# A change to a kernel

A Trainium2 kernel in Tile. Each change is traced through the code before it is run; then its result is given, and at the end why.

## The inputs

From the reference program:

~~~python
D_MODEL = 1024
BATCH = 1
SEQ = 256
DEPTH = 2
HEAD_DIM = 64
ROPE_THETA = 10000.0
NORM_EPS = 1e-6
Q_BLOCK = 128
NEG_INF = -1e30
FORCE_SELECT = 1e9
NSA_HEADS = 8
NSA_KV_GROUPS = 2
NSA_HEADS_PER_GROUP = NSA_HEADS // NSA_KV_GROUPS
NSA_CMP_LEN = 32
NSA_CMP_STRIDE = 16
NSA_SEL_LEN = 64
NSA_SEL_TOPK = 16
NSA_WINDOW = 512
NSA_BRANCHES = 3
MOBA_HEADS = 8
MOBA_BLOCK = 256
MOBA_TOPK = 3
MEM_LEN = 256
MEM_HEADS = 4
RET_HEADS = 4
RET_QK_DIM = D_MODEL // RET_HEADS
RET_V_DIM = 2 * D_MODEL // RET_HEADS
RET_CHUNK = 128
NSA_Q_W = NSA_HEADS * HEAD_DIM
NSA_KV_W = NSA_KV_GROUPS * HEAD_DIM
MOBA_W = MOBA_HEADS * HEAD_DIM
MEM_W = MEM_HEADS * HEAD_DIM
RET_QK_W = RET_HEADS * RET_QK_DIM
RET_V_W = RET_HEADS * RET_V_DIM
EVEN_SPLITS = (NSA_Q_W, NSA_KV_W, NSA_KV_W, NSA_KV_W, NSA_KV_W, NSA_KV_W, NSA_KV_W,
               NSA_BRANCHES * NSA_HEADS, NSA_Q_W,
               MOBA_W, MOBA_W, MOBA_W, MOBA_W,
               MEM_W, MEM_W)
def setup_inputs(seed: int = 0) -> dict:
    key = jax.random.key(seed)
    ks = jax.random.split(key, 24)
    def nrm(k, shape, scale):
        return jax.random.normal(k, shape, jnp.float32) * scale
    def gain(k):
        return 1.0 + nrm(k, (D_MODEL,), 0.02)
    x = nrm(ks[0], (BATCH, SEQ, D_MODEL), 1.0)
    mem = nrm(ks[1], (BATCH, MEM_LEN, D_MODEL), 1.0)
    positions = jnp.broadcast_to(jnp.arange(SEQ, dtype=jnp.int32)[None, :], (BATCH, SEQ))
    cmp_in = NSA_CMP_LEN * HEAD_DIM
    return {
        'x': x,
        'mem': mem,
        'positions': positions,
        'l0_norm_g': gain(ks[2]),
        'l0_w_in': nrm(ks[3], (D_MODEL, EVEN_IN_W), D_MODEL ** -0.5),
        'l0_nsa_gate_b': nrm(ks[4], (NSA_BRANCHES * NSA_HEADS,), 0.1),
        'l0_cmp_pe_k': nrm(ks[5], (NSA_CMP_LEN, HEAD_DIM), 0.1),
        'l0_cmp_w1_k': nrm(ks[6], (NSA_CMP_LEN, HEAD_DIM, HEAD_DIM), cmp_in ** -0.5),
        'l0_cmp_w2_k': nrm(ks[7], (HEAD_DIM, HEAD_DIM), HEAD_DIM ** -0.5),
        'l0_cmp_pe_v': nrm(ks[8], (NSA_CMP_LEN, HEAD_DIM), 0.1),
        'l0_cmp_w1_v': nrm(ks[9], (NSA_CMP_LEN, HEAD_DIM, HEAD_DIM), cmp_in ** -0.5),
        'l0_cmp_w2_v': nrm(ks[10], (HEAD_DIM, HEAD_DIM), HEAD_DIM ** -0.5),
        'l0_w_mem_kv': nrm(ks[11], (D_MODEL, 2 * MEM_W), D_MODEL ** -0.5),
        'l0_w_out': nrm(ks[12], (EVEN_OUT_W, D_MODEL), EVEN_OUT_W ** -0.5),
        'l1_norm_g': gain(ks[13]),
        'l1_w_in': nrm(ks[14], (D_MODEL, ODD_IN_W), D_MODEL ** -0.5),
        'l1_w_mem_kv': nrm(ks[15], (D_MODEL, 2 * MEM_W), D_MODEL ** -0.5),
        'l1_w_out': nrm(ks[16], (ODD_OUT_W, D_MODEL), ODD_OUT_W ** -0.5),
        'mem_norm_g': gain(ks[17]),
        'final_norm_g': gain(ks[18]),
    }
def setup_inputs(seed=0):
    import zlib
    import numpy as np
    out = dict(_drawn_inputs(seed))
    spreads = {}
    factors = {'l0_norm_g': 8.0,
     'l0_nsa_gate_b': 8.0,
     'l0_cmp_pe_k': 8.0,
     'l0_cmp_pe_v': 4.818,
     'l1_norm_g': 2.733,
     'l1_w_mem_kv': 3.138,
     'mem_norm_g': 8.0,
     'final_norm_g': 2.912}
    for name, (base, spread) in spreads.items():
        noise = np.random.default_rng([zlib.crc32(name.encode()), seed]).standard_normal(out[name].shape)
        drawn = base * np.exp(spread * noise) if base else spread * noise
        out[name] = jnp.asarray(drawn.astype(out[name].dtype))
    for name, factor in factors.items():
        out[name] = (out[name] * factor).astype(out[name].dtype)
    return out
~~~

## The kernel

This version passes the check below. Parts that the changes do not touch are left out, as marked.

~~~python
from collections import deque
from contextlib import ExitStack
import numpy as np
import concourse.bass as bass
import concourse.tile as tile
from concourse import mybir
from concourse._compat import with_exitstack
F32 = mybir.dt.float32
F32R = mybir.dt.float32r
I32 = mybir.dt.int32
AF = mybir.ActivationFunctionType
ALU = mybir.AluOpType
AX = mybir.AxisListType
P = 128
T = 256
D = 1024
KT = 8
# ... lines 18 to 31 stand in the diff
LARGE = 20480
C1 = 6.28125
C2 = 0.0019350051879882812
C3 = 2 * np.pi - C1 - C2
C_ID = 0
C_CAUSAL = 128
C_CMP = 512
C_TMASK = 542
# ... lines 40 to 44 left out
V_GATE = 16
V_PEK = 40
V_PEV = 72
V_END = 104
@with_exitstack
def trunk(
# ... lines 51 to 54 left out
    xtok: bass.AP,
# ... lines 56 to 65 left out
    w280: bass.AP,
    wout: bass.AP,
    out: bass.AP,
):
# ... lines 70 to 72 left out
    V, S, G, PE = nc.vector, nc.scalar, nc.gpsimd, nc.tensor
    count, turns = [0], [0]
    early = {}
    def tl(tag, shape, bufs=1, dt=F32):
        if tag in early:
            return early.pop(tag)
        count[0] += 1
        return sb.tile(shape, dt, tag=tag, bufs=bufs, name=f"{tag}_{count[0]}")
    def bank(tag):
        count[0] += 1
        if tag == "s":
            turns[0] += 1
            tag = f"s{turns[0] % 2}"
        return pp.tile([P, 512], F32, tag=tag, bufs=BANKS[tag], name=f"{tag}_{count[0]}")
    def load(t, src):
        nc.sync.dma_start(t, src)
        return t
    def after(ins, *others):
        for other in others:
            tc.add_manual_dep(ins.ins, other.ins.name,
                              mybir.DependencyInfo(mybir.DependencyClass.Sync, mybir.DependencyReason.DATA), reason="pair")
    def side_by_side(todo, *others):
        for i, (out, lhs, rhs, start, stop) in enumerate(todo):
# ... lines 96 to 102 stand in the diff
            pass
    def rsqrt_steps(y, v, n):
        i1 = tl("rs_i", [P, 16], 2, I32)[:, :n]
        t = tl("rs_t", [P, 16], 2)[:, :n]
        V.tensor_scalar(i1, v.bitcast(I32), 1, None, op0=ALU.logical_shift_right)
        V.tensor_scalar(y.bitcast(I32), i1, -1.0, 1597463007.0, op0=ALU.mult, op1=ALU.add)
        for _ in range(3):
            V.tensor_tensor(t, y, y, ALU.mult)
            V.scalar_tensor_tensor(t, t, -0.5, v, op0=ALU.mult, op1=ALU.mult)
            V.scalar_tensor_tensor(y, t, 1.5, y, op0=ALU.add, op1=ALU.mult)
            yield
    def split(raw, cols):
        hi = tl("whi", [P, 1024], NB, F32R)[:, :cols]
        lo = tl("wlo", [P, 1024], NB, F32R)[:, :cols]
# ... lines 117 to 131 stand in the diff
    def finish():
        while halves:
# ... lines 134 to 145 stand in the diff
        for tasks in (first, active):
            for task in list(tasks):
                if next(task, True):
                    tasks.remove(task)
            while tasks is first and waiting and waiting[0][0] <= made:
                first.append(waiting.popleft()[1])
                next(first[-1])
    def is_free(tag):
        return free.get(tag, 0) <= slot[0] and not (crowded and tag == "tr")
    def take(n=1, tags=FREE[:4]):
        while sum(is_free(tag) for tag in tags) < n:
            yield
        got = [tag for tag in tags if is_free(tag)][:n]
        for tag in got:
            free[tag] = 1 << 30
        return got
    def give(*tags):
        for tag in tags:
            free[tag] = slot[0] + 1
    def drive(stage, every=1):
        for i, _ in enumerate(stage):
            if i % every == 0:
                turn()
    def drain(n=0):
        while len(waiting) + len(active) + len(first) > n:
# ... lines 171 to 176 stand in the diff
        made.update(names)
    def mm3(ps, lh, ll, rh, rl, start, stop, shared=False):
        PE.matmul(ps, lh, rh, start=start, stop=False, skip_group_check=shared)
        PE.matmul(ps, lh, rl, start=False, stop=False, skip_group_check=shared)
        return PE.matmul(ps, ll, rh, start=False, stop=stop, skip_group_check=shared)
    def project(lhs, cols=512, tags=("pj", "pj")):
        hi, lo = lhs
        ps = [bank(tag) for tag in tags]
        for k0 in range(0, KT, 2):
            wh, wl = unit()
            for tok in range(2):
                yield
                for j in range(2):
                    kt = k0 + j
                    ts = slice(tok * P, (tok + 1) * P)
                    cs = slice(j * cols, (j + 1) * cols)
                    mm3(ps[tok][:, :cols], hi[:, kt, ts], lo[:, kt, ts], wh[:, cs], wl[:, cs], kt == 0, kt == KT - 1)
                finish()
        return [p[:, :cols] for p in ps]
    def turned_unit(ps, lhs, wh, wl, kts, cts):
        hi, lo = lhs
        for ct in cts:
            for j, kt in enumerate(kts):
# ... lines 200 to 207 stand in the diff
                yield
                turned_unit(ps, lhs, wh, wl, (kt, kt + 1), range(2 * half, 2 * half + 2))
                finish()
        return ps
    def project_mem(lhs):
        hi, lo = lhs
        ps = [bank("pj") for _ in range(2)]
        for k0 in range(0, KT, 2):
            wh, wl = unit()
            yield
            turned_unit(ps, lhs, wh, wl, (k0, k0 + 1), range(2))
            finish()
            yield
            for tok in range(2):
                for j in range(2):
                    kt = k0 + j
                    ts = slice(tok * P, (tok + 1) * P)
                    c = slice(j * 512 + 256, j * 512 + 512)
                    mm3(ps[1][:, tok * T : (tok + 1) * T], hi[:, kt, ts], lo[:, kt, ts], wh[:, c], wl[:, c],
                        kt == 0 and tok == 0, kt == KT - 1, True)
        return ps
    def now(stage):
        while True:
            slot[0] += 1
# ... lines 232 to 235 left out
    def spread(col, dst):
        b = bank("tr")
        for tok in range(2):
            PE.matmul(b[:, tok * P : (tok + 1) * P], col[:, tok : tok + 1].to_broadcast([P, P]), ident,
                      start=True, stop=True)
        V.tensor_copy(dst, b[:, :T])
    def transposes(blocks, tag="t"):
        b = bank(tag)
        for i, a in enumerate(blocks):
            PE.transpose(b[:, i * P : (i + 1) * P], a, ident)
        return b[:, : P * len(blocks)]
    def rotate(ps, cos, sin, heads, half):
        n = heads * 2 * half
        shp = [P, heads, 2, half]
        pv = ps.rearrange("p (h two d) -> p h two d", h=heads, two=2)
        a = tl("rot_a", [P, 512], 2)[:, :n]
        b = tl("rot_b", [P, 512])[:, :n]
        cb = cos.unsqueeze(1).unsqueeze(1).to_broadcast(shp)
        sbr = sin.unsqueeze(1).to_broadcast(shp)
        V.tensor_tensor(a.rearrange("p (h two d) -> p h two d", h=heads, two=2), pv, cb, ALU.mult)
        V.tensor_tensor(b.rearrange("p (h two d) -> p h two d", h=heads, two=2), pv[:, :, ::-1, :], sbr, ALU.mult)
        V.tensor_tensor(a, a, b, ALU.add)
        return a
    def gain_cast(raw, g, hi, k0, kts):
        for kt in kts:
            S.activation(hi[:, kt], raw[:, kt - k0], AF.Copy, scale=g[:, kt : kt + 1])
    def gain_low(raw, g, hi, lo, k0, kts):
        for kt in kts:
            V.scalar_tensor_tensor(lo[:, kt], raw[:, kt - k0], g[:, kt : kt + 1], hi[:, kt].bitcast(F32),
                                   op0=ALU.mult, op1=ALU.subtract)
    seed = tl("seed", [P, 1])
    V.memset(seed, 0.0)
    vect = tl("vec", [P, V_END])
    posi = tl("pos", [P, 2], 1, I32)
    cpak = tl("cst", [P, (LARGE - BASE) // 4])[:, :C_END]
# ... lines 271 to 277 stand in the diff
    xraw, wraw = [], []
    for q in range(4):
        if q % 2 == 0:
            xraw.append(tl("raw", [P, 1024], NRAW).rearrange("p (k t) -> p k t", k=4))
        wraw.append(tl("raw", [P, 1024], NRAW))
    held = {}
    for tag, shape, bufs, dt in (
        ("whi", [P, 1024], NB, F32R), ("wlo", [P, 1024], NB, F32R), ("y", [P, 2, 4, T], 2, F32R), ("pt", [P, 2, 512], 2, F32),
        ("ym", [P, 2, 2, T], 1, F32R), ("s2", [P, 2, T], NS, F32), ("rot_a", [P, 512], 2, F32), ("rot_b", [P, 512], 1, F32),
        ("tmp2", [P, 512], 3, F32), ("yf", [P, T], 2, I32), ("rb", [P, T], 2, F32), ("rbm", [P, T], 1, F32),
        ("ctr", [P, T], 1, F32), ("str", [P, 2, T], 1, F32), ("vcr", [P, 2, 2, 64], 1, F32),
    ):
        held[tag] = tl(tag, shape, bufs, dt)
    early.update(held)
    posr = tl("yf", [P, T], 2, I32)
    with tc.manual_schedule(engines={mybir.EngineType.SP, mybir.EngineType.Activation}):
        nc.scalar.dma_start(vect, vec)
        load(wraw[0][:, 0:512], w512[2][:, 0:512])
        for k in range(2):
            nc.scalar.dma_start(xraw[0][:, k : k + 1], xT[:, k : k + 1])
        load(wraw[0][:, 512:1024], w512[2][:, 512:1024])
        S.activation(seed, seed, AF.Sin)
        for q in range(1, 4):
            load(xraw[q // 2][:, 2 * (q % 2) : 2 * (q % 2) + 2], xT[:, 2 * q : 2 * q + 2])
            load(wraw[q], w512[2 + q // 2][:, (q % 2) * 1024 : (q % 2 + 1) * 1024])
# ... lines 303 to 314 stand in the diff
            gain_low(xraw[q // 2], vect[:, V_G0 : V_G0 + 8], xh, xl, 4 * (q // 2), range(2 * q, 2 * q + 2))
            for j in range(2):
                wh, wl = split(wraw[q][:, j * 512 : (j + 1) * 512], 512)
                kt = 2 * q + j
# ... lines 319 to 326 stand in the diff
        for tok in range(2):
            S.activation(rows[tok], rows[tok], AF.Square, accum_out=ss[:, tok : tok + 1])
            yield
        V.tensor_scalar(ss, ss, 1.0 / width, EPS, op0=ALU.mult, op1=ALU.add)
        yield from rsqrt_steps(rstd, ss, 2)
    names = ["nz", "ksw", "nq", "e0", "m0", "mz", "mq", "mk", "mv", "e1", "m1",
             "rq0", "rk0", "rv0", "rz0", "rv1", "rz1", "rq1", "rk1", "rv2", "rz2", "rv3", "rz3"]
    W = {n: 2 * i for i, n in enumerate(names)}
# ... lines 335 to 407 stand in the diff
        yield
        for i, z in enumerate(zs):
            sz = szT[:, 2 * i : 2 * i + 2]
            V.scalar_tensor_tensor(sz, sz, 1.0, z, op0=ALU.add, op1=ALU.mult)
    def scaled(ps, rb, scale, dst):
        V.scalar_tensor_tensor(dst, ps.rearrange("p (k t) -> p k t", k=2), scale,
                               rb.unsqueeze(1).to_broadcast([P, 2, T]), op0=ALU.mult, op1=ALU.mult)
    szn = tl("v4", [P, 4, T], NV)
    def heads(ps, name, dst):
        for tok in range(2):
# ... lines 418 to 425 stand in the diff
            S.copy(dst[:, :, tok * P : (tok + 1) * P], b.rearrange("p (k t) -> p k t", t=P))
            give(tag)
    SPAN = (slice(0, P), slice(P, 3 * P))
    HALF = (slice(0, T), slice(T, 2 * T))
    def softmax_scale(p, sm, spans, gate, on_scalar):
        V.reciprocal(sm, sm)
        if gate is not None:
            V.tensor_tensor(sm, sm, gate().rearrange("p a h -> p h a"), ALU.mult)
        for hh in range(2):
            for tok, a in enumerate(spans):
                if 2 * hh + tok == on_scalar:
                    S.activation(p[:, hh, a], p[:, hh, a], AF.Copy, scale=sm[:, hh, tok : tok + 1])
                else:
                    V.tensor_scalar(p[:, hh, a], p[:, hh, a], sm[:, hh, tok : tok + 1], None, op0=ALU.mult)
    def couple(jobs, causal, products, close, name, need=None):
        spans, cols, blocks = (SPAN, 384, range(3)) if causal else (HALF, 512, (0, 2, 1, 3))
        tags = yield from take(4, FREE)
        ss, todo = [], []
        for i, (q, k, gate) in enumerate(jobs):
            ss.append([bank(tag) for tag in tags[2 * i : 2 * i + 2]])
            for tok, a in enumerate(spans):
                for hh in range(2):
                    rows = slice(64 * hh, 64 * hh + 64)
                    todo.append((ss[i][hh][:, a], q[rows, tok * P : (tok + 1) * P], k[rows, : a.stop - a.start], True, True))
        side_by_side(todo)
        yield
        ps, ms, ns, pts = [[None] * 2 for _ in range(4)]
        def maxima(i):
# ... lines 454 to 456 left out
            for hh in range(2):
                if causal:
                    for tok, a in enumerate(spans):
                        V.tensor_tensor_reduce(ps[i][:, hh, a], ss[i][hh][:, a],
                                               cpak[:, C_CAUSAL + a.start : C_CAUSAL + a.stop], -1.0, 3e38,
                                               ALU.add, ALU.min, ms[i][:, hh, tok : tok + 1])
                else:
                    V.tensor_reduce(ms[i][:, hh], ss[i][hh].rearrange("p (a k) -> p a k", a=2), AX.X, ALU.max, negate=True)
            if causal:
                give(*tags[2 * i : 2 * i + 2])
        def exponentials(i):
            for hh in range(2):
                for tok, a in enumerate(spans):
                    src = ps[i][:, hh, a] if causal else ss[i][hh][:, a]
                    S.activation(ps[i][:, hh, a], src, AF.Exp, bias=ms[i][:, hh, tok : tok + 1],
                                 scale=-1.0 if causal else 1.0, accum_out=ns[i][:, hh, tok : tok + 1])
            if not causal:
                give(*tags[2 * i : 2 * i + 2])
        def scale(i):
            softmax_scale(ps[i], ns[i], spans, jobs[i][2], 0 if jobs[i][2] is None and causal else 3)
        def turned(i):
            held = yield from take(2, FREE)
            return [(tag, transposes([ps[i][:, hh, b * P : (b + 1) * P] for b in blocks], tag)) for hh, tag in enumerate(held)]
        def copies(i, held):
            pts[i] = tl("pt", [P, 2, 512], 2)
            for hh, (tag, b) in enumerate(held):
                got = S.copy(pts[i][:, hh, :cols], b)
                give(tag)
# ... lines 485 to 490 left out
        while need is not None and "gates" not in made:
            yield
        exponentials(1)
        scale(0)
# ... lines 495 to 497 left out
        scale(1)
# ... lines 499 to 504 left out
        while need is not None and need not in made:
            yield
        tag, = yield from take(1, ("o",))
        o = bank(tag)
        side_by_side(products(o, pts), got)
        made.add(name)
# ... lines 511 to 515 left out
    def gated(o, szT, y, kts):
        n = (kts.stop - kts.start) * T
        yf = tl("tmp2", [P, 512], 3)[:, :n].rearrange("p (k t) -> p k t", t=T)
        V.tensor_tensor(yf, o[:, :n].rearrange("p (k t) -> p k t", t=T), szT[:, kts], ALU.mult)
        give("o")
        yield
        S.copy(y[:, 0, kts], yf)
        yield
        V.tensor_tensor(y[:, 1, kts], yf, y[:, 0, kts].bitcast(F32), ALU.subtract)
    def mem_keys(ps, rstd, rb, kT, v):
        scaled(ps[0], rb, 1.0, kT)
        for tok in range(2):
            S.activation(v[:, tok], ps[1][:, tok * T : (tok + 1) * T], AF.Copy, scale=rstd[:, tok : tok + 1])
    def mem_attention(eqT, kT, v, szT, y, name=None):
        def products(o, pts):
            return [(o[hh * 64 : hh * 64 + 64, pr * T : pr * T + T], v[:, kt, (2 * pr + hh) * 64 : (2 * pr + hh + 1) * 64],
                     pts[pr][:, hh, kt * T : (kt + 1) * T], kt == 0, kt == 1)
                    for pr in range(2) for kt in range(2) for hh in range(2)]
        yield from couple([(eqT[:, pr], kT[:, pr], None) for pr in range(2)], False, products,
                          lambda o: making(gated(o, szT, y, slice(0, 2)), "Ym"), name)
    kT = vsw = qT = gates = kcBD = vcR = pcT = yn = eqT = szm = mh = ml = rstdm = rbm = memk = memv = ym = szb = mq = mk = mvt = yb = k1 = v1m = None
    def sparse_keys(ps):
        nonlocal kT, vsw
# ... lines 539 to 546 stand in the diff
                    yield
                rs.append(rotate(ps[tok][:, :256], tabs["k"][0][:, tok], tabs["k"][1][:, tok], 4, 32))
                S.activation(vsw[:, tok], ps[tok][:, 256:], AF.Copy, scale=rstd0[:, tok : tok + 1])
            give("s0", "s1")
            yield
            yield
            tag, = yield from take()
            b = transposes([rs[tok][:, i * P : (i + 1) * P] for i in range(2) for tok in range(2)], tag)
            yield
            S.copy(kT, b.rearrange("p (k t) -> p k t", k=2))
# ... lines 557 to 564 stand in the diff
        qT = tl("v4", [P, 4, T], NV)
        active.append(making(heads(ps, "q", qT), "qT"))
    def compress():
        nonlocal gates, kcBD, vcR
        ps = yield from project((xh, xl), 280, ("pj", "t"))
        gates = tl("gates", [P, 2, 24])
        kcBD = tl("kcbd", [P, 30])
        G.memset(kcBD, 0.0)
        vcR = tl("vcr", [P, 2, 2, 64])
# ... lines 574 to 608 stand in the diff
            pe = vect[:, (V_PEK, V_PEV)[i] : (V_PEK, V_PEV)[i] + 32].rearrange("p (b l) -> p b l", b=2)
            for l2 in range(2):
                for g in range(2):
                    gs = slice(g * 64, (g + 1) * 64)
                    win = b[gs, i * T + l2 : i * T + T]
                    src = bass.AP(tensor=win.tensor, offset=win.offset, ap=[list(win.ap[0]), [2, 16], [16, 15]])
                    got = V.tensor_tensor(blk[l2 * 64 : (l2 + 1) * 64, :, g, :], src,
# ... lines 616 to 622 stand in the diff
        side_by_side([(hb[64 * i : 64 * i + 64, :30], w1t[i][:, lp], blks[i][:, lp].rearrange("p g n -> p (g n)"),
                       lp == 0, lp == 15) for lp in range(16) for i in range(2)], got)
        yield
        h = tl("hid", [P, 30])
        S.activation(h, hb[:, :30], AF.Exp, scale=-1.0)
        yield
        V.tensor_scalar(h, h, 1.0, None, op0=ALU.add)
        V.reciprocal(h, h)
# ... lines 631 to 634 left out
        PE.matmul(hb[:64, 64:94], w2t[:64, 0:64], h[:64], start=True, stop=True)
        for g in range(2):
            PE.matmul(hb[:, 128 + g * 64 : 192 + g * 64], srep[:, g].rearrange("p a b -> p (a b)"),
                      w2t[64:, 64:128], start=True, stop=True)
        yield
        for g in range(2):
            S.copy(kcBD[g * 64 : (g + 1) * 64, g * 15 : (g + 1) * 15], hb[:64, 64 + g * 15 : 79 + g * 15])
        for a in range(4):
            rows = slice(32 * a, 32 * a + 15)
            S.copy(vcR[rows, a // 2, a % 2], hb[rows, 128 + 64 * (a % 2) : 192 + 64 * (a % 2)])
        give("o")
        while "qT" not in made:
            yield
        yield from compressed_scores()
    def compressed_scores():
        nonlocal pcT
        tag, = yield from take()
        s = bank(tag)
        for tok in range(2):
            for pr in range(4):
                c = (tok * 4 + pr) * 30
                PE.matmul(s[:, c : c + 30], qT[:, pr, tok * P : (tok + 1) * P], kcBD, start=True, stop=True)
        pc = tl("tmp2", [P, 512], 3).rearrange("p (a h n) -> p a h n", a=2, h=8)
        G.memset(pc, 0.0)
        yield
        sc = tl("sc", [P, 2, 8, 15])
        V.tensor_tensor(sc, s[:, :240].rearrange("p (a h n) -> p a h n", a=2, h=8),
                        cpak[:, C_CMP : C_CMP + 30].rearrange("p (a n) -> p a n", a=2).unsqueeze(2)
                        .to_broadcast([P, 2, 8, 15]), ALU.add)
        mx = tl("cmx", [P, 2, 8])
        give(tag)
# ... lines 666 to 668 left out
        S.activation(sc, sc, AF.Exp)
        yield
        V.tensor_reduce(mx, sc, AX.X, ALU.add)
        V.reciprocal(mx, mx)
        V.tensor_tensor(mx, mx, gates[:, :, 0:8], ALU.mult)
# ... lines 674 to 677 left out
        tag, = yield from take()
        b = transposes([pc[:, tok, 4 * u : 4 * u + 4].rearrange("p h n -> p (h n)") for u in range(2) for tok in range(2)], tag)
        yield
        S.copy(pcT.rearrange("p u t -> p (u t)"), b)
        give(tag)
    def sparse_couple(pr):
# ... lines 684 to 691 left out
        yield from couple([(qT[:, pr], kT[:, br - 1], lambda br=br: gates[:, :, br * 8 + 2 * pr : br * 8 + 2 * pr + 2]) for br in (1, 2)],
                          True, products, lambda o: making(gated(o, szn, yn, slice(pr, pr + 1)), *(["Yn"] if pr == 3 else [])), f"yn{pr}", "pcT")
# ... lines 694 to 702 left out
    def memory_rows():
# ... lines 704 to 706 left out
        for q in range(2):
            mraw = load(tl("raw", [P, 1024], NRAW), memT[:, 4 * q : 4 * q + 4].rearrange("p k t -> p (k t)")).rearrange("p (k t) -> p k t", k=4)
            yield
            for half in range(2):
# ... lines 711 to 713 left out
                gain_low(mraw, vect[:, V_GM : V_GM + 8], mh, ml, 4 * q, kts)
    def memory_scale():
        nonlocal rstdm, rbm
        mrow = [load(tl("raw", [P, 1024], NRAW), memtok[:, tok]) for tok in range(2)]
        rstdm = tl("rstdm", [P, 2])
        yield
        yield from row_scale(mrow, rstdm, D)
        yield
        rbm = tl("rbm", [P, T])
        tag, = yield from take()
        b = bank(tag)
        for tok in range(2):
            PE.matmul(b[:, tok * P : (tok + 1) * P], rstdm[:, tok : tok + 1].to_broadcast([P, P]), ident, start=True, stop=True)
        yield
        V.tensor_copy(rbm, b[:, :T])
        give(tag)
    def memory_keys():
        nonlocal memk, memv
        assert {"mh", "rbm"} <= made
        ps = yield from project_mem((mh, ml))
        memk = tl("s2", [P, 2, T], NS)
        memv = tl("s2", [P, 2, T], NS)
        def post():
            mem_keys(ps, rstdm, rbm, memk, memv)
            yield
        active.append(making(post(), "memk"))
    def block_gates():
        nonlocal szb
        ps = yield from project_turned((xh, xl))
        szb = tl("v4", [P, 4, T], NV)
        active.append(making(gate_path(ps, rb0, szb), "szb"))
    def block_queries():
        nonlocal mq
        ps = yield from project((xh, xl))
        mq = tl("v4", [P, 4, T], NV)
        active.append(making(heads(ps, "q", mq), "mq"))
    def block_keys():
        nonlocal mk
        ps = yield from project((xh, xl))
        mk = tl("v4", [P, 4, T], NV)
        active.append(making(heads(ps, "k", mk), "mk"))
    def block_values():
        nonlocal mvt
        ps = yield from project((xh, xl))
        mvt = tl("v4", [P, 2, 512], NV)
        def post():
            for tok in range(2):
                S.activation(mvt[:, tok], ps[tok], AF.Copy, scale=rstd0[:, tok : tok + 1])
            yield
        active.append(making(post(), "mvt"))
    def block_couple(c):
# ... lines 765 to 774 left out
        yield from couple([(mq[:, 2 * c + i], mk[:, 2 * c + i], None) for i in range(2)], True, products,
                          lambda o: making(gated(o, szb, yb, slice(2 * c, 2 * c + 2)), f"Yb{c}"), f"yb{c}")
    def memory_keys1():
        nonlocal k1, v1m
        ps = yield from project_mem((mh, ml))
        k1 = tl("s2", [P, 2, T], NS)
        v1m = tl("s2", [P, 2, T], NS)
        mem_keys(ps, rstdm, rbm, k1, v1m)
# ... lines 783 to 794 stand in the diff
        drive(sparse_queries())
        waiting.append(({"qT", "kT"}, sparse_couple(0)))
        waiting.extend(({f"yn{pr - 1}"}, sparse_couple(pr)) for pr in range(1, 4))
        drive(sparse_gates())
        drive(block_keys())
        drive(block_queries())
        active.append(making(memory_rows(), "mh"))
        drive(block_values())
        active.append(making(memory_scale(), "rbm"))
        drive(block_gates())
        waiting.extend(({"mq", "mk", "mvt", "szb", f"yb{c - 1}" if c else "yn3"}, block_couple(c)) for c in range(2))
        drive(memory_queries())
        crowded = True
        drive(memory_keys())
    def part(acc, tok, c0, n, y, k, wh, wl, start, stop):
        ts = slice(tok * P, (tok + 1) * P)
        mm3(acc[tok][c0 // 512][:, c0 % 512 : c0 % 512 + n], y[:, 0, k, ts], y[:, 1, k, ts], wh[:, c0 : c0 + n],
            wl[:, c0 : c0 + n], start, stop, tok == 1 and c0 >= 512)
    def out_project(ys, last=False):
        acc = [[bank("pj"), bank("pj")], [bank("pj"), bank("tr")]]
        todo = []
        for y, n, first, names in ys:
            for k0 in range(0, n, 2):
                todo.append((y, k0, first + k0 // 2, names[k0 * len(names) // n : max(k0 * len(names) // n + 1, (k0 + 2) * len(names) // n)]))
        total = len(todo)
        kept = []
        for i, (y, k0, idx, needs) in enumerate(todo):
            while not made.issuperset(needs):
                turn()
            for u in range(2):
                wh, wl = unit()
                yield
                finish()
                if i >= total - (2 if last else 1):
                    kept.append((y, k0 + u, wh, wl))
                    continue
                for tok in range(2):
                    if tok:
                        yield
                    for c in range(2):
                        part(acc, tok, c * 512, 512, y, k0 + u, wh, wl, i == 0 and u == 0, False)
        if last:
            rest = bank("s")
            for tok, c0, n in ((0, 0, 512), (0, 512, 512), (1, 0, 512), (1, 512, 512 - CUT), (1, 1024 - CUT, CUT)):
                for j, k in enumerate(kept):
                    dst = [[rest, rest]] * 2 if c0 + CUT == D else acc
                    part(dst, tok, c0, n, *k, c0 + CUT == D and j == 0, j == len(kept) - 1)
            acc.append(rest)
        else:
            for c in range(2):
                for tok in range(2):
                    for j, k in enumerate(kept):
                        part(acc, tok, c * 512, 512, *k, False, j == len(kept) - 1)
        return acc
    x0 = [load(tl("v4", [P, D], NV), xtok[:, tok]) for tok in range(2)]
    g1 = load(tl("v4", [P, D], NV), grow[0:1].to_broadcast([P, D]))
    ym = tl("ym", [P, 2, 2, T], 1, F32R)
    waiting.append(({"eqT", "szm", "memk", "yb1"}, mem_attention(eqT, memk, memv, szm, ym)))
    acc = None
    def first_out():
        nonlocal acc
# ... lines 856 to 862 stand in the diff
    rstd1 = tl("rstd1", [P, 2])
    rb1 = tl("rb", [P, T], 2)
    for c in range(2):
        for tok in range(2):
            ts = slice(tok * P, (tok + 1) * P)
            cc = slice(c * 512, (c + 1) * 512)
            V.tensor_tensor(x0[tok][:, cc], acc[tok][c], x0[tok][:, cc], ALU.add)
            xg = tl("tmp2", [P, 512], 3)
            V.tensor_tensor(xg, x0[tok][:, cc], g1[:, cc], ALU.mult)
            b = transposes([xg[:, i * P : (i + 1) * P] for i in range(4)], "tsso"[2 * c + tok]).rearrange("p (k t) -> p k t", t=P)
            ks = slice(4 * c, 4 * c + 4)
            S.copy(x1h[:, ks, ts], b)
            V.tensor_tensor(x1l[:, ks, ts], b, x1h[:, ks, ts].bitcast(F32), ALU.subtract)
    for c in range(2):
        for tok in range(2):
            junk = tl("rot_b", [P, 512])
            S.activation(junk, x0[tok][:, c * 512 : (c + 1) * 512], AF.Square, accum_out=ss1[:, tok, c : c + 1])
    v1 = tl("v1", [P, 2])
    V.tensor_tensor(v1, ss1[:, :, 0], ss1[:, :, 1], ALU.add)
    V.tensor_scalar(v1, v1, 1.0 / D, EPS, op0=ALU.mult, op1=ALU.add)
    rsqrt(rstd1, v1, 2)
    spread(rstd1, rb1)
    ctr = tl("ctr", [P, T])
    str_ = tl("str", [P, 2, T])
    V.tensor_tensor(ctr, cs[:, 64:], rb1, ALU.mult)
    V.scalar_tensor_tensor(str_[:, 0], sn[:, 64:], -1.0, rb1, op0=ALU.mult, op1=ALU.mult)
    V.tensor_tensor(str_[:, 1], sn[:, 64:], rb1, ALU.mult)
    now(memory_keys1())
    eqT1 = szm1 = None
    def memory_queries1():
        nonlocal eqT1, szm1
        ps_e = yield from project_turned((x1h, x1l))
# ... lines 895 to 897 left out
        now(gate_path(ps_e[1:], rb1, szm1))
# ... lines 899 to 901 left out
    def ret_qk(name):
        both = tl("v4", [P, 2, 2, T], NV)
        ps = now(project_turned((x1h, x1l)))
        for i in range(2):
# ... lines 906 to 909 left out
            V.tensor_tensor(both[:, i], both[:, i], b, ALU.add)
        return [both[:, i] for i in range(2)]
    def ret_head(h, q, k, vh, vl, sz, y):
        dec = load(tl("tmp2", [P, 512], 3)[:, :384], decay[h])
        s = bank("s")
        for d in range(2):
            PE.matmul(s[:, 0:T], k[:, d, 0:P], q[:, d], start=d == 0, stop=d == 1)
        for d in range(2):
            PE.matmul(s[:, T : T + P], k[:, d, P:T], q[:, d, P:T], start=d == 0, stop=d == 1)
# ... lines 919 to 922 left out
        S.copy(sh, sd)
        V.tensor_tensor(sl, sd, sh.bitcast(F32), ALU.subtract)
        for tok in range(2):
            o = bank("os"[tok])
            for j in range(tok + 1):
                cc = slice((0, P, T)[tok + j], (0, P, T)[tok + j] + P)
                mm3(o, sh[:, cc], sl[:, cc], vh[:, j], vl[:, j], j == 0, j == tok)
            st6 = tl("bn6", [P, 6], 2)
            mv = tl("bn2", [P, 2], 2)
            rs = tl("bnr", [P, 2], 2)
# ... lines 933 to 949 left out
        ps = now(project((x1h, x1l)))
        vh = tl("v4", [P, 2, 512], NV, F32R)
        vl = tl("v4", [P, 2, 512], NV, F32R)
        for tok in range(2):
# ... lines 954 to 956 left out
        ps = now(project((x1h, x1l)))
        sz = tl("v4", [P, 2, 512], NV)
        for tok in range(2):
# ... lines 960 to 976 left out
    def gather(tok, n):
        ss = sums[tok]
# ... lines 979 to 992 left out
    with tc.manual_schedule(engines={mybir.EngineType.DVE, mybir.EngineType.Activation}):
# ... lines 994 to 1012 left out
    for tok in range(2):
# ... lines 1014 to 1028 left out
def _arrays(a):
# ... lines 1030 to 1060 left out
    w280 = chunk(w0, np.concatenate([ar(512, 256), gcols]))
# ... lines 1062 to 1077 left out
def kernel(**inputs):
# ... lines 1079 to 1082 left out
    for name, v in _arrays(inputs).items():
        v = np.ascontiguousarray(v)
        arrays["in_" + name] = v
        args.append(nc.dram_tensor("in_" + name, v.shape, mybir.dt.from_np(v.dtype), kind="ExternalInput").ap())
    args.append(nc.dram_tensor("out_y", (T, D), F32, kind="ExternalOutput").ap())
# ... lines 1088 to 1091 left out
~~~

## The check

Each version is built for the chip and then run in the instruction-level simulator with its race detector on. The run must end, and the outputs must be finite and agree with the reference within bounds. A version can fail by a data race, a semaphore race, a deadlock, NaN or inf, wrong values, a read of memory that it has not written, or a refusal by the build. The simulator fills memory that was never written with NaN and refuses most reads of bytes that still belong to an earlier tile. Tile gives a tile its slot at its first write; tiles of one tag take their slots in the order in which the code first writes them, while other ready work may be reordered; a deadlock over slots is found when the kernel is built. The race detector takes semaphore waits and drains, with what follows from them, as order. Queue order serves between TensorE's matmuls and transposes, except in the row-tile case below; on another engine it does not order a compute instruction's write after an earlier compute instruction's read, whatever the distance. It also counts as data races, when nothing orders them, two engines on one PSUM bank and 32-partition quadrant, reads included; two matmuls from different row tiles of one tiling mode into one bank and quadrant; and two Pool instructions in which different Q7 cores both read or both write the same 16 partitions, the cores being counted from each operand's start partition. A wait on an engine's compute instruction covers its earlier compute instructions. Most reads of SBUF or PSUM bytes last written under another tensor's name are refused, padding included.

## Change 1, to the kernel above

~~~diff
--- before.py
+++ after.py
@@ -18,14 +18,17 @@
 EPS = 1e-6
 NV = 9
 NB = 4
-MANUAL = {mybir.EngineType.DVE, mybir.EngineType.Activation, mybir.EngineType.PE}
+MANUAL = {mybir.EngineType.DVE, mybir.EngineType.Activation, mybir.EngineType.PE, mybir.EngineType.Pool, mybir.EngineType.SP}
 AHEAD = 2
+DEPTH = 4
+HP = 2
 NRAW = 6
 NS = 8
 CUT = 256
 BANKS = {"pj": 3, "tr": 1, "t": 1, "s0": 1, "s1": 1, "o": 1}
 FREE = ("s0", "s1", "t", "tr", "o")
 NEG = -1e30
+AT = {"sum": 5, "spread": 10, "sin": 5, "ret": 3, "rsin": 10, "nsa": 10, "cmp": 13, "blk": 18, "hid": 22, "q": 17}
 MAGIC = 12582912.0
 PI_LO = 3.1415925
 BASE = 16512 + 32 + 416 + 32
@@ -96,7 +99,7 @@
             ins = PE.matmul(out, lhs, rhs, start=start, stop=stop)
             if i == 0:
                 after(ins, *others)
-            else:
+            elif not strict:
                 tc.keep_in_program_order(ins)
     def rsqrt(y, v, n):
         for _ in rsqrt_steps(y, v, n):
@@ -117,15 +120,19 @@
         S.copy(hi, raw)
         V.tensor_tensor(lo, raw, hi.bitcast(F32), ALU.subtract)
         return hi, lo
-    coming, ready, halves = deque(), deque(), deque()
+    coming, raws, ready, halves = deque(), deque(), deque(), deque()
+    def feed():
+        while coming and len(raws) < DEPTH:
+            src, cols = coming.popleft()
+            raws.append(load(tl("raw", [P, 1024], NRAW)[:, :cols], src))
     def fetch():
-        src, cols = coming.popleft()
-        raw = ahead.pop(0) if ahead else load(tl("raw", [P, 1024], NRAW)[:, :cols], src)
-        if len(coming) < 2:
+        feed()
+        raw = raws.popleft()
+        if len(coming) + len(raws) < 2:
             hi, lo = [tl("v4", [P, 1024], NV, F32R) for _ in range(2)]
         else:
-            hi = tl("whi", [P, 1024], NB, F32R)[:, :cols]
-            lo = tl("wlo", [P, 1024], NB, F32R)[:, :cols]
+            hi = tl("whi", [P, 1024], NB, F32R)[:, : raw.shape[1]]
+            lo = tl("wlo", [P, 1024], NB, F32R)[:, : raw.shape[1]]
         S.copy(hi, raw)
         halves.append((lo, raw, hi))
         ready.append((hi, lo))
@@ -134,12 +141,13 @@
             lo, raw, hi = halves.popleft()
             V.tensor_tensor(lo, raw, hi.bitcast(F32), ALU.subtract)
     def unit():
-        while coming and len(ready) <= AHEAD + (len(coming) <= 2):
+        while (coming or raws) and len(ready) <= AHEAD + (len(coming) + len(raws) <= 2):
             fetch()
+        feed()
         if len(ready) <= len(halves):
             finish()
         return ready.popleft()
-    crowded = False
+    strict = crowded = False
     waiting, first, active, made, slot, free = deque(), [], [], set(), [0], {}
     def turn():
         slot[0] += 1
@@ -171,6 +179,9 @@
             turn()
     def pause(n):
         for _ in range(n):
+            yield
+    def until(n):
+        while slot[0] < n:
             yield
     def making(task, *names):
         yield from task
@@ -200,8 +211,8 @@
                 c = slice(j * 512 + ct * P, j * 512 + ct * P + P)
                 mm3(ps[ct // 2][:, (ct % 2) * T : (ct % 2 + 1) * T], wh[:, c], wl[:, c], hi[:, kt], lo[:, kt],
                     kt == 0 and ct % 2 == 0, kt == KT - 1, True)
-    def project_turned(lhs):
-        ps = [bank("pj") for _ in range(2)]
+    def project_turned(lhs, tags=("pj", "pj")):
+        ps = [bank(tag) for tag in tags]
         for kt in range(0, KT, 2):
             wh, wl = unit()
             for half in range(2):
@@ -271,7 +282,9 @@
     warm = tl("p", [P, 2, 512], 2)[:, 0]
     G.memset(warm, 0.0)
     ident = cpak[:, C_ID : C_ID + P]
-    xrow = [tl("v4", [P, D], NV) for _ in range(2)]
+    squares = [tl("v4", [P, 2, 512], NV) for _ in range(2)]
+    ones = tl("ones", [P, 1])
+    V.memset(ones, 1.0)
     xh = tl("big", [P, KT, T], 4, F32R)
     xl = tl("big", [P, KT, T], 4, F32R)
     ps_k = [bank(f"s{tok}") for tok in range(2)]
@@ -303,12 +316,13 @@
         load(cpak, cst)
         load(posi, pos)
         load(posr, posrow.to_broadcast([P, T]))
-        ahead = [load(tl("raw", [P, 1024], NRAW)[:, :560], w280[u // 2][:, u % 2 * 560 : u % 2 * 560 + 560]) for u in range(4)]
-        for tok in range(2):
-            load(xrow[tok], xtok[:, tok])
+        for u in range(4):
+            raws.append(load(tl("raw", [P, 1024], NRAW)[:, :560], w280[u // 2][:, u % 2 * 560 : u % 2 * 560 + 560]))
     wb = bank("t")
     for _ in range(6):
         PE.matmul(wb[:, :256], warm[:, 0:P], warm[:, :256], start=True, stop=True)
+    def square(q):
+        S.activation(squares[q // 2][:, q % 2], xraw[q // 2][:, 2 * (q % 2) : 2 * (q % 2) + 2].rearrange("p k t -> p (k t)"), AF.Square)
     with tc.manual_schedule(engines=MANUAL):
         for q in range(4):
             gain_cast(xraw[q // 2], vect[:, V_G0 : V_G0 + 8], xh, 4 * (q // 2), range(2 * q, 2 * q + 2))
@@ -319,8 +333,9 @@
                 for tok in range(2):
                     ts = slice(tok * P, (tok + 1) * P)
                     mm3(ps_k[tok], xh[:, kt, ts], xl[:, kt, ts], wh, wl, kt == 0, kt == KT - 1)
+            if q:
+                square(q - 1)
     rstd0 = tl("rstd0", [P, 2])
-    rq0 = tl("rq0", [P, 2])
     rb0 = tl("rb", [P, T], 2)
     def row_scale(rows, rstd, width):
         ss = tl("ss", [P, 2], 2)
@@ -335,73 +350,90 @@
     def stream(*what):
         for w in what:
             for u in range(4):
-                if w == "280":
-                    coming.append((w280[u // 2][:, (u % 2) * 560 : (u % 2) * 560 + 560], 560))
-                elif isinstance(w, int):
+                if isinstance(w, int):
                     if u < 2:
                         coming.append((wout[w][:, u * 1024 : u * 1024 + 1024], 1024))
                 else:
                     coming.append((w512[W[w] + u // 2][:, (u % 2) * 1024 : (u % 2) * 1024 + 1024], 1024))
-    stream("280", "nq", "nz", "mk", "mq", "mv", "mz", "e0", "m0", 1, 2, 3, 4, 0, "m1", "e1", "rq0", "rk0", "rv0", "rz0", "rv1",
+    stream("nq", "nz", "mk", "mq", "mv", "mz", "e0", "m0", 1, 2, 3, 4, 0, "m1", "e1", "rq0", "rk0", "rv0", "rz0", "rv1",
            "rz1", "rq1", "rk1", "rv2", "rz2", "rv3", "rz3", 5, 6, 7, 8, 9, 10, 11, 12, 13)
     ang = tl("tmp2", [P, 512], 3)[:, :320]
     kk = tl("tmp2", [P, 512], 3)[:, :320]
     sn = tl("trig", [P, 320], 2)
     cs = tl("trig", [P, 320], 2)
     posf = tl("posf", [P, 2])
+    turns_of = tl("rbm", [P, T])
     tabs = {}
     for name in "qk":
         tabs[name] = (tl("ct" + name, [P, 2, 32]), tl("st" + name, [P, 2, 2, 32]))
     def angles(E, cols):
         E.tensor_scalar(kk[:, cols], ang[:, cols], float(1 / (2 * np.pi)), MAGIC, op0=ALU.mult, op1=ALU.add)
         E.tensor_scalar(kk[:, cols], kk[:, cols], -MAGIC, None, op0=ALU.add)
+        yield
         for c in (C1, C2, C3):
-            E.scalar_tensor_tensor(ang[:, cols], kk[:, cols], -float(c), ang[:, cols], op0=ALU.mult, op1=ALU.add)
+            if E is V:
+                E.scalar_tensor_tensor(ang[:, cols], kk[:, cols], -float(c), ang[:, cols], op0=ALU.mult, op1=ALU.add)
+            else:
+                E.tensor_scalar(turns_of, kk[:, cols], -float(c), None, op0=ALU.mult)
+                E.tensor_tensor(ang[:, cols], turns_of, ang[:, cols], ALU.add)
         E.tensor_scalar(ang[:, cols], ang[:, cols], PI_LO, -PI_LO, op0=ALU.min, op1=ALU.max)
+        yield from until(AT["sin"] if E is V else AT["rsin"])
+        S.activation(sn[:, cols], ang[:, cols], AF.Sin)
+        S.activation(cs[:, cols], ang[:, cols], AF.Sin, scale=0.5)
+        yield
+        S.activation(cs[:, cols], cs[:, cols], AF.Square)
+        S.activation(cs[:, cols], cs[:, cols], AF.Copy, scale=-2.0, bias=1.0)
     def tables():
         V.tensor_copy(posf, posi)
         for tok in range(2):
             V.tensor_scalar(ang[:, 32 * tok : 32 * tok + 32], cpak[:, C_FREQ : C_FREQ + 32], posf[:, tok : tok + 1], None,
                             op0=ALU.mult)
-        angles(V, slice(0, 64))
+        yield from angles(V, slice(0, 64))
+        made.add("trig")
+    def tables1():
+        yield from until(AT["ret"])
         G.tensor_copy(kk[:, 64:], posr)
         G.tensor_scalar(ang[:, 64:], kk[:, 64:], cpak[:, C_RFREQ : C_RFREQ + 1], None, op0=ALU.mult)
-        angles(V, slice(64, 320))
-        yield
-        yield
-        S.activation(sn, ang, AF.Sin)
-        S.activation(cs, ang, AF.Sin, scale=0.5)
-        yield
-        S.activation(cs, cs, AF.Square)
-        S.activation(cs, cs, AF.Copy, scale=-2.0, bias=1.0)
+        yield from angles(G, slice(64, 320))
     def norms():
-        yield from row_scale(xrow, rstd0, D)
-        V.tensor_scalar(rq0, rstd0, 0.125, None, op0=ALU.mult)
-        yield from pause(3)
+        sq = squares[0][:, 0]
+        for part in (squares[0][:, 1], squares[1][:, 0], squares[1][:, 1]):
+            G.tensor_tensor(sq, sq, part, ALU.add)
+        G.tensor_tensor(sq[:, :T], sq[:, :T], sq[:, T:], ALU.add)
+        yield from until(AT["sum"])
         tag, = yield from take()
         b = bank(tag)
         for tok in range(2):
+            PE.matmul(b[:, 256 + tok : 257 + tok], sq[:, tok * P : (tok + 1) * P], ones, start=True, stop=True)
+        yield
+        ss = tl("ss", [P, 2], 2)
+        V.tensor_scalar(ss, b[:, 256:258], 1.0 / D, EPS, op0=ALU.mult, op1=ALU.add)
+        yield from rsqrt_steps(rstd0, ss, 2)
+        yield from until(AT["spread"])
+        for tok in range(2):
             PE.matmul(b[:, tok * P : (tok + 1) * P], rstd0[:, tok : tok + 1].to_broadcast([P, P]), ident, start=True, stop=True)
         while "trig" not in made:
             yield
-        for name, rs in (("k", rstd0), ("q", rq0)):
-            ct, st = tabs[name]
-            for tok in range(2):
-                r = rs[:, tok : tok + 1]
-                V.tensor_scalar(ct[:, tok], cs[:, 32 * tok : 32 * tok + 32], r, None, op0=ALU.mult)
-                V.tensor_scalar(st[:, tok, 0], sn[:, 32 * tok : 32 * tok + 32], r, -1.0, op0=ALU.mult, op1=ALU.mult)
-                V.tensor_scalar(st[:, tok, 1], sn[:, 32 * tok : 32 * tok + 32], r, None, op0=ALU.mult)
-            made.add("tab" + name)
-            yield
-            if name == "k":
-                V.tensor_copy(rb0, b[:, :T])
-                give(tag)
-    def gate_path(ps, rb, szT):
+        (ck, sk), (cq, sq) = tabs["k"], tabs["q"]
+        for tok in range(2):
+            r = rstd0[:, tok : tok + 1]
+            S.activation(ck[:, tok], cs[:, 32 * tok : 32 * tok + 32], AF.Copy, scale=r)
+            S.activation(sk[:, tok, 1], sn[:, 32 * tok : 32 * tok + 32], AF.Copy, scale=r)
+        S.activation(sk[:, :, 0], sk[:, :, 1], AF.Copy, scale=-1.0)
+        made.add("tabk")
+        yield
+        S.copy(rb0, b[:, :T])
+        give(tag)
+        S.activation(cq, ck, AF.Copy, scale=0.125)
+        S.activation(sq, sk, AF.Copy, scale=0.125)
+        made.add("tabq")
+    def gate_path(ps, rb, szT, tags=()):
         zs = []
         for i, p in enumerate(ps):
             zs.append(tl("tmp2", [P, 512], 3).rearrange("p (k t) -> p k t", k=2))
             V.scalar_tensor_tensor(zs[i], p.rearrange("p (k t) -> p k t", k=2), 0.5,
                                    rb.unsqueeze(1).to_broadcast([P, 2, T]), op0=ALU.mult, op1=ALU.mult)
+        give(*tags)
         yield
         for i, z in enumerate(zs):
             S.activation(szT[:, 2 * i : 2 * i + 2], z, AF.Tanh)
@@ -418,8 +450,7 @@
             while "tab" + name not in made:
                 yield
             r = rotate(ps[tok], tabs[name][0][:, tok], tabs[name][1][:, tok], 8, 32)
-            yield
-            yield
+            yield from pause(HP)
             tag, = yield from take()
             b = transposes([r[:, i * P : (i + 1) * P] for i in range(4)], tag)
             yield
@@ -539,8 +570,7 @@
         kT = tl("s2", [P, 2, T], NS)
         vsw = tl("s2", [P, 2, T], NS)
         def post():
-            while "tabq" not in made:
-                yield
+            yield from until(AT["nsa"])
             rs = []
             for tok in range(2):
                 if tok:
@@ -557,8 +587,9 @@
             give(tag)
         active.append(making(post(), "kT", "vsw"))
     def sparse_gates():
-        ps = yield from project_turned((xh, xl))
-        active.append(gate_path(ps, rb0, szn))
+        tags = yield from take(2)
+        ps = yield from project_turned((xh, xl), tags)
+        active.append(gate_path(ps, rb0, szn, tags))
     def sparse_queries():
         nonlocal qT
         ps = yield from project((xh, xl))
@@ -574,35 +605,34 @@
         G.memset(vcR, 0.0)
         active.append(making(compressed(ps), "pcT"))
     def compressed(ps):
+        yield from until(AT["cmp"])
+        yield from take(1, ("o",))
+        b = bank("o")
+        rs = []
+        for tok in range(2):
+            rs.append(rotate(ps[tok][:, :128], tabs["k"][0][:, tok], tabs["k"][1][:, tok], 2, 32))
+            V.scalar_tensor_tensor(gates[:, tok], ps[tok][:, 256:280], rstd0[:, tok : tok + 1],
+                                   vect[:, V_GATE : V_GATE + 24], op0=ALU.mult, op1=ALU.add)
+        vct = tl("tmp2", [P, 512], 3)
+        for tok in range(2):
+            S.activation(vct[:, tok * P : (tok + 1) * P], ps[tok][:, 128:256], AF.Copy, scale=rstd0[:, tok : tok + 1])
+        give("t")
+        yield
+        S.activation(gates, gates, AF.Exp, scale=-1.0)
+        yield
+        yield
+        for tok in range(2):
+            PE.transpose(b[:, tok * P : (tok + 1) * P], rs[tok], ident)
+            PE.transpose(b[:, T + tok * P : T + (tok + 1) * P], vct[:, tok * P : (tok + 1) * P], ident)
+        yield
+        V.tensor_scalar(gates, gates, 1.0, None, op0=ALU.add)
+        V.reciprocal(gates, gates)
+        made.add("gates")
+        yield from until(AT["blk"])
         w1t = [load(tl("v4", [P, 16, 64], NV), w1[i]) for i in range(2)]
         w2t = tl("yf", [P, T], 2)[:, :P]
         for i in range(2):
             load(w2t[64 * i : 64 * i + 64], w2)
-        while "tabq" not in made:
-            yield
-        yield from pause(2)
-        yield from take(1, ("o",))
-        b = bank("o")
-        rs = []
-        for tok in range(2):
-            rs.append(rotate(ps[tok][:, :128], tabs["k"][0][:, tok], tabs["k"][1][:, tok], 2, 32))
-            V.scalar_tensor_tensor(gates[:, tok], ps[tok][:, 256:280], rstd0[:, tok : tok + 1],
-                                   vect[:, V_GATE : V_GATE + 24], op0=ALU.mult, op1=ALU.add)
-        vct = tl("tmp2", [P, 512], 3)
-        for tok in range(2):
-            S.activation(vct[:, tok * P : (tok + 1) * P], ps[tok][:, 128:256], AF.Copy, scale=rstd0[:, tok : tok + 1])
-        give("t")
-        yield
-        S.activation(gates, gates, AF.Exp, scale=-1.0)
-        yield
-        yield
-        for tok in range(2):
-            PE.transpose(b[:, tok * P : (tok + 1) * P], rs[tok], ident)
-            PE.transpose(b[:, T + tok * P : T + (tok + 1) * P], vct[:, tok * P : (tok + 1) * P], ident)
-        yield
-        V.tensor_scalar(gates, gates, 1.0, None, op0=ALU.add)
-        V.reciprocal(gates, gates)
-        made.add("gates")
         blks = []
         for i in range(2):
             blk = tl("tmp2", [P, 512], 3)[:, :480].rearrange("p (a g n) -> p a g n", a=16, g=2)
@@ -616,7 +646,7 @@
                                           pe[gs, l2].unsqueeze(2).to_broadcast([64, 16, 15]), ALU.add)
             blks.append(blk)
             yield
-        yield from pause(2)
+        yield from until(AT["hid"])
         srep = tl("yf", [P, T], 2)[64:].rearrange("p (g a n) -> p g a n", g=2, a=4)
         G.memset(srep, 0.0)
         hb = bank("o")
@@ -783,12 +813,17 @@
     def started(n):
         while len(waiting) > n:
             turn()
-    while len(ready) < 4:
-        fetch()
-        finish()
+    with tc.manual_schedule(engines=MANUAL - {mybir.EngineType.SP}):
+        for u in range(4):
+            fetch()
+            finish()
+            if u == 0:
+                square(3)
+    strict = True
     with tc.manual_schedule(engines=MANUAL):
-        active.append(making(tables(), "trig"))
+        active.append(tables())
         active.append(norms())
+        active.append(tables1())
         free["t"] = free["s0"] = free["s1"] = 1 << 30
         sparse_keys(ps_k)
         drive(compress())
@@ -856,7 +891,7 @@
         acc = yield from out_project([(yn, 4, 1, ("Yn",)), (yb, 4, 3, ("Yb0", "Yb1")), (ym, 2, 0, ("Ym",))])
     with tc.manual_schedule(engines=MANUAL):
         drive(first_out())
-    crowded = False
+    strict = crowded = False
     x1h = tl("big", [P, KT, T], 4, F32R)
     x1l = tl("big", [P, KT, T], 4, F32R)
     ss1 = tl("ss1", [P, 2, 2])
~~~

### Trace

1. Hunks in order.
- Constants: `MANUAL` gains Pool and SP; `DEPTH`, `HP` and `AT` are new.
- `side_by_side`: no `keep_in_program_order` when `strict`.
- Weights: `raws` with `feed()`, up to 4 raw tiles ahead of `fetch()`.
- `unit`, `until`, and `project_turned` with tags.
- `xrow` becomes `squares` (tag v4, 2 tiles); `ones` is new; `xtok` loads leave the start; `square(q)` on ACT; `rq0` removed.
- `"280"` leaves `stream`; `turns_of` takes tag rbm; angles 64:320 move to Pool; the statistic becomes Pool adds plus a matmul with `ones`; tables move to ACT.
- `sparse_keys`, `sparse_gates` and `compressed` get slot numbers, taken banks s0/s1 and later `w1t` loads.
- Start and end: `fetch` under a manual block, `strict` set and cleared.

2. Does dropping `keep_in_program_order` free the row-tile matmuls? `strict = True` stands directly before `with tc.manual_schedule(engines=MANUAL)`, and PE is in `MANUAL`. It is cleared after the `first_out` block, also manual. Between those blocks only loads and tile calls appear. PE order therefore stays as written.

3. Raw slots, 6. `xraw` takes 2 and `wraw` 4. The four w280 loads need four releases; `wraw[0..3]` end with their `split`, emitted without needing w280. In the start block, u=0 finds `raws` at 4 and does not load; `square(3)` follows. At u=1 `feed()` loads nq[0] into a released slot; the readers of `xraw` and `wraw` (cast, `gain_low`, `split`, squares) are all emitted by then. No cycle here.

4. Middle trip: `unit()` pops one raw (3 left), copies it, then `feed()` loads one. Live: 4 in `raws` and 1 in `halves`. One `mraw` makes 6. `memory_scale` adds two `mrow` loads: the second may be a seventh and waits on SP for the V subtraction of the half. That subtraction is in `finish()`, emitted after the same turn; the first reader of `mrow` is at least a turn later. V does not wait on `mrow` before it. At the next `unit()` `mrow[0]` has had its Square, so the count is `mrow[1]` + 4 + 1 = 6. `memory_rows` has some hidden lines, but its printed parts end a tile before the next is loaded.

5. Last trip of the stream: `len(coming) + len(raws) < 2` is tested after `raws.popleft()`, as the old test came after `coming.popleft()`. The same last two units get v4 tiles. For w280, `raw.shape[1]` is 560, matching the slices `project` uses with cols 280.

6. The statistic. `squares[q // 2][:, q % 2]` gets 2·256 columns for k tiles 2q, 2q+1. All four are written by ACT: q=0..2 after q=1..3, and q=3 in the start block, before `norms` is first stepped. The Pool sums the four into `squares[0][:, 0]`, then folds 512 to 256, so each column is one token summed over tiles. `PE.matmul(b[:, 256 + tok : 257 + tok], sq[...], ones, ...)` contracts the partitions, giving [128,1] per token. The input is `xraw` without the gain, which is what the old `row_scale` squared. Values agree up to rounding; Pool touches no PSUM.

7. Does the later `start=True` spread into columns 0..255 of the same bank spoil columns 256, 257? The Trainium skill's PSUM page says such a matmul clears written bits over the bank, not data. Besides, V has read those columns in program order before, and Tile orders same-bank pairs of two engines within a tile. Closed.

8. Slots by hand. Turn 1: V angles begin; Pool adds. Turn 3: `tables1` starts. Turn 5: Sin for 0:64; `norms` takes tr, since t, s0, s1 are marked busy. Turn 6: "trig" is made; rsqrt yields at 6, 7, 8; `until(10)` holds at 9. Turn 10: spread, k tables. `post` also wakes at 10, but `norms` stands before it in `active`, so `tabs["k"]` and `rstd0` are written before `rotate`. Turn 11: `rb0`, q tables, tr returned. The removed `while "tabq"` loops are thus covered by counts: `compressed` runs from 13.

9. Table values: `sk[:, :, 1]` is sin·r, `sk[:, :, 0]` its negative, and q is 0.125 of k. These are the old products. AF.Copy with a [P,1] scale is already used.

10. `turns_of`: 256 columns for 64:320. It pops the early rbm tile; Pool writes it in `tensor_scalar` before `tensor_tensor` reads it. The real `rbm` is a second tile written much later. Pool operands here all start at partition 0, so each core keeps its own partitions; Tile supplies the in-place orders. Multiplying and adding separately gives the same reduction to rounding, since `kk` is a small integer and C1, C2 are short.

11. tmp2, 3 slots: `ang` and `kk` have their last emitted reads by turn 10; `vct` is written at 13, the two `blk` at 18 and 19, and `zs` at 25. rot_a, 2 slots: `post` transposes its pair at turn 13 before `compressed` rotates, being earlier in `active`. yf: `posr` is read at turn 3, `w2t` is loaded at 18, `srep` at 22 uses `posr`'s slot.

12. Could `sparse_gates` holding banks leave `szn` unwritten when `gated` reads it? `post` gives s0, s1 at 11, retakes s0 at 13 and returns it at 14. At slot 16 `take(2)` gets s0, s1 at once. Eight yields end at 24; `gate_path` runs 25, 26, 27 and returns the banks at 25. `heads` uses t or tr and makes qT at 23. `couple(0)` finds four tags at 26 at the earliest and its products need "pcT", which follows `compressed_scores`, after hb at 22 and several yields. `szn` comes first. `take` claims its tags together, and no task waits, while holding a tag, for anything that needs that tag, so the takes progress.

13. v4, 9 slots: the squares and `w1t` are finished early; qT, szn, mk, mq, mvt and szb are six, leaving three for `x0` and `g1`. In-order SP does not stall on these.

14. Space: `ones` replaces `rq0`, both a few padded bytes; v4, raw and rbm keep their sizes. `cpak` is allocated before `ones`, so `BASE` is untouched. `assert {"mh", "rbm"} <= made` has 16 turns from `memory_scale`'s start, whose own yields are about nine; contention could eat some but a miss is not shown.

15. Weighing: no fault followed from a step. The riskiest new access is `rotate` in `post` at slot 10, closed by `norms` preceding it in `active` and `made.add("tabk")` at turn 10. Next is the seventh raw tile, closed by `finish()` after the turn. A pass is forecast, with in-order SP slots as the main doubt.

Verdict before the run: it passes the check (chance of passing: 75 in 100).

### Result

The version passed the check. It also gave the right result on a Trainium2 chip.

## Why change 1 passed

A near version read memory that it had not written, or went out of bounds:

~~~text
RuntimeError: Attempt to read data for sbuf tensor v4_7_69 (id: 12) accessed memory that's uninitialized
~~~

From that version to this one:

~~~diff
--- before.py
+++ after.py
@@ -29,5 +29,5 @@
 FREE = ("s0", "s1", "t", "tr", "o")
 NEG = -1e30
-AT = {"sum": 4, "spread": 9, "sin": 5, "ret": 3, "rsin": 10, "nsa": 10, "cmp": 13, "blk": 18, "hid": 22, "q": 17}
+AT = {"sum": 5, "spread": 10, "sin": 5, "ret": 3, "rsin": 10, "nsa": 10, "cmp": 13, "blk": 18, "hid": 22, "q": 17}
 MAGIC = 12582912.0
 PI_LO = 3.1415925
@@ -814,7 +814,10 @@
         while len(waiting) > n:
             turn()
-    while len(ready) < 4:
-        fetch()
-        finish()
+    with tc.manual_schedule(engines=MANUAL - {mybir.EngineType.SP}):
+        for u in range(4):
+            fetch()
+            finish()
+            if u == 0:
+                square(3)
     strict = True
     with tc.manual_schedule(engines=MANUAL):
~~~

The weakest place is the new token statistic. The Pool adds `squares[0][:, 1], squares[1][:, 0], squares[1][:, 1]` into `squares[0][:, 0]`, so all four quarters must be written first.

The projection loop calls `square(q - 1)` under `if q:` for q = 1, 2, 3, which writes only quarters 0, 1 and 2. The fourth, `squares[1][:, 1]`, is written solely by `square(3)` at `if u == 0:` in the start block. That call stands before `active.append(norms())`, and Tile orders the Pool read after the ACT write.

The near version has `while len(ready) < 4:` with only `fetch()` and `finish()`, so nothing writes that quarter. Its message names `v4_7_69`. Counting the calls of `tl` (seed, vec, pos, cst, p, then the two squares) makes the second square tile number 7. The message does not name the reader; it is likely the last of the three Pool additions.

The near version's other `AT` values only move the matmul with `ones`, the spread and what follows them in `norms` one slot earlier; the Pool additions stand before `until(AT["sum"])` in both, and no write is supplied. The deciding rule, a refused read of unwritten bytes, comes from the checker and the message.

The trace in hindsight. Step 6 decided it: "q=3 in the start block, before `norms` is first stepped" is the fact whose absence broke the near version. Step 15 ranked `rotate` at slot 10 as riskiest instead, so the weight was misplaced although the closure was made.

The slot recount agrees: `trig` at 6, spread at 10 and qT at 23. The 16 turns before the assert are eight of `block_gates` and, if it projects like the others, eight of `memory_queries`, whose lines are left out.

The pass settles the open doubts of steps 4, 14 and 15: the possible seventh raw tile, in-order SP slots, and the assert on `mh` and `rbm`. Step 4 rested partly on left-out lines of `memory_rows`, and step 12's timing of pcT on left-out lines of `compressed`.

To carry over. When a reduction is moved onto pieces written by a skewed loop such as `if q: square(q - 1)`, count the pieces written against the pieces read, and find the line that writes the last one before the reader.
